# A change to a kernel

A Trainium2 kernel in Tile for eight cores. Each change is traced through the code before it is run; then its result is given, and at the end why.

## The inputs

From the reference program:

~~~python
D_MODEL = 2048
BATCH = 1
SEQ = 256
DEPTH = 1
PLE_DIM = 256
ATTN_HEADS = 8
ATTN_HEAD_DIM = 128
ATTN_BLOCK = 128
MLSTM_HEADS = 4
MLSTM_QK_DIM = 128
MLSTM_V_DIM = 256
MLSTM_CHUNK = 64
CONV_WIDTH = 4
ATTN_WIDTH = ATTN_HEADS * ATTN_HEAD_DIM
MLSTM_QK_WIDTH = MLSTM_HEADS * MLSTM_QK_DIM
MLSTM_WIDTH = MLSTM_HEADS * MLSTM_V_DIM
MIX_WIDTH = ATTN_WIDTH + MLSTM_WIDTH
D_FF = -(-8 * D_MODEL // (3 * 256)) * 256
IN_WIDTHS = (ATTN_WIDTH, ATTN_WIDTH, ATTN_WIDTH, ATTN_HEADS,
             MLSTM_QK_WIDTH, MLSTM_QK_WIDTH, MLSTM_WIDTH, MLSTM_HEADS, MLSTM_HEADS, MLSTM_WIDTH)
IN_COLS = sum(IN_WIDTHS)
EPS = 1e-6
kernel_name = 'fox_mlstm_parallel_hybrid_block'
_first_inputs = setup_float32
_narrow_inputs = setup_float32
~~~

The reference program's inputs, by name, type and shape, before any split over the cores:

~~~text
x: bfloat16 [1, 256, 2048]
p: bfloat16 [1, 1, 256, 256]
w_norm_mix: bfloat16 [1, 2048]
w_in: bfloat16 [1, 2048, 6160]
fox_f_bias: bfloat16 [1, 8]
q_norm_w: bfloat16 [1, 128]
k_norm_w: bfloat16 [1, 128]
mlstm_conv_w: bfloat16 [1, 4, 1024]
mlstm_conv_b: bfloat16 [1, 1024]
mlstm_i_bias: bfloat16 [1, 4]
mlstm_f_bias: bfloat16 [1, 4]
mlstm_out_norm_w: bfloat16 [1, 1024]
w_out: bfloat16 [1, 2048, 2048]
w_norm_ffn: bfloat16 [1, 2048]
w_ffn_gate: bfloat16 [1, 2048, 5632]
w_ffn_up: bfloat16 [1, 2048, 5632]
w_ffn_down: bfloat16 [1, 5632, 2048]
w_norm_ple: bfloat16 [1, 2048]
w_ple_gate: bfloat16 [1, 2048, 2048]
w_ple_proj: bfloat16 [1, 256, 2048]
w_ple_post_norm: bfloat16 [1, 2048]
~~~

## The kernel

This version passes the check below. Parts that the changes do not touch are left out, as marked.

~~~python
import concourse.bass as bass
from concourse import mybir
from concourse.replica_groups import get_hbm_peer
BF = mybir.dt.bfloat16
F32 = mybir.dt.float32
ALU = mybir.AluOpType
ACTF = mybir.ActivationFunctionType
AX = mybir.AxisListType
GROUPS = [list(range(8))]
EPS = 1e-6
QS = 128 ** -0.5
BIG = 1e30
D = 2048
NFF = 704
def input_shard_spec():
    c = ("core_a", "core_b", "hbm")
    q = ("hbm", "core_a", "core_b")
    pair = ("core_a", "core_b")
    return {
        "x": (None, None, "hbm"),
        "w_norm_mix": (None, "hbm"),
        "w_in": (None, "hbm", None),
# ... lines 23 to 36 left out
class InOrder:
    def __init__(self, tc, eng):
        self.tc, self.eng, self.last, self.on = tc, eng, None, True
    def __getattr__(self, name):
        fn = getattr(self.eng, name)
        def call(*a, **k):
            one = fn(*a, **k)
            ins = getattr(one, "ins", None)
            if ins is not None:
                if self.on and self.last is not None:
                    self.tc.add_manual_dep(ins, self.last, mybir.DependencyInfo(mybir.DependencyClass.NoSync,
                                                                                mybir.DependencyReason.DATA))
                self.last = ins.name
            return one
        return call
def kernel(tc, ins, outs):
    nc = tc.nc
    out = outs[0][0]
    V, A, PE, GP, SP = nc.vector, nc.scalar, nc.tensor, nc.gpsimd, nc.sync
    with tc.sbuf_pool(name="sb", bufs=1) as sb, tc.sbuf_pool(name="wk", bufs=2) as wk, tc.sbuf_pool(name="ov", bufs=1) as ov, \
            tc.psum_pool(name="ps", bufs=6) as ps, tc.psum_pool(name="pt", bufs=2) as pt:
        def T(name, shape, dt=F32):
            return sb.tile(shape, dt, name=name)
        def O(name, kb, shape, dt=F32):
            return ov.tile(shape, dt, name=name, offset=int(kb * 1024))
        def P(name, shape=(128, 512), dt=F32):
            return ps.tile(list(shape), dt, name=name, tag="acc")
        def PT(name, shape, dt=BF):
            return pt.tile(list(shape), dt, name=name, tag="tp")
        mm = PE.matmul
        tsl = [slice(0, 128), slice(128, 256)]
        rvg = T("rvg", [128, 8])
        rvq = [T(f"rvq{t}", [128, 2, 1, 128]) for t in range(2)]
        rvm = [T(f"rvm{t}", [128, 2, 128]) for t in range(2)]
        rvv = [T(f"rvv{t}", [128, 3, 128]) for t in range(2)]
        rvo = [T(f"rvo{t}", [128, 1, 128]) for t in range(2)]
        m1 = [T(f"m1{h}", [128, 256], BF) for h in range(2)]
        e1 = [T(f"e1{h}", [128, 8, 256], BF) for h in range(2)]
        m2 = [T(f"m2{h}", [128, 258 + 4 * h], BF) for h in range(2)]
        e2 = [T(f"e2{h}", [128, 8, 258 + 4 * h], BF) for h in range(2)]
        m3 = [T(f"m3{h}", [128, 8, 256], BF) for h in range(2)]
        e3 = [e1[h][:, :, 0:256] for h in range(2)]
        m4 = [T(f"m4{h}", [128, 258 + 2 * h], BF) for h in range(2)]
        m5 = [T(f"m5{h}", [128, 256], BF) for h in range(2)]
        shared = [rvg[:]] + [r[:] for r in rvq + rvm + rvv + rvo + e1 + e2]
        with tc.collective(replica_groups=GROUPS, shared_outs=shared, sems=21) as cc:
            body(tc, ins, out, T, O, P, PT, wk, cc, rvg, rvq, rvm, rvv, rvo, m1, e1, m2, e2, m3, e3, m4, m5)
def body(tc, ins, out, T, O, P, PT, wk, cc, rvg, rvq, rvm, rvv, rvo, m1, e1, m2, e2, m3, e3, m4, m5):
    nc = tc.nc
    GP, SP = nc.gpsimd, nc.sync
    V, A, PE = (InOrder(tc, e) for e in (nc.vector, nc.scalar, nc.tensor))
    mm = PE.matmul
    tsl = [slice(0, 128), slice(128, 256)]
    def swap(i, dst, src, ns=1500):
        for arm in tc.SwitchCoreId([mybir.EngineType.Pool]):
            pr = get_hbm_peer(arm.pa)
            cc.remote_dma(dst, src, remote_sem=cc.sems[i], pid=pr.peer_pid, routing_id=pr.peer_routing_id,
                          dma_engine_mask=pr.peer_dma_mask)
        cc.wait_inc(cc.sems[i], 16, acquire=[dst], expected_ns=ns)
    hist = []
    NOSYNC = mybir.DependencyInfo(mybir.DependencyClass.NoSync, mybir.DependencyReason.DATA)
    SYNC = mybir.DependencyInfo(mybir.DependencyClass.Sync, mybir.DependencyReason.DATA)
    def bulk(dst, src, after=None, depth=3):
        one = SP.dma_start(out=dst, in_=src)
        if hist:
            tc.add_manual_dep(one.ins, hist[-1], NOSYNC)
        if len(hist) >= depth:
            tc.add_manual_dep(one.ins, hist[-depth], SYNC)
        if after is not None:
            tc.add_manual_dep(one.ins, after, SYNC)
        hist.append(one.ins.name)
    xsrc = ins["x"][0].rearrange("(t p) d -> p t d", p=128)
    x = O("x", 24, [128, 2, 1024], BF)
    prm = T("prm", [8, 128], BF)
    bias = T("bias", [128, 3], BF)
    prm2 = T("prm2", [12, 128], BF)
    A.dma_start(out=prm[:], in_=ins["w_norm_mix"][0].rearrange("(k p) -> k p", p=128))
    for t in range(2):
        SP.dma_start(out=x[:, t, :], in_=xsrc[:, t, :])
    pid = SP.partition_id()
    j2 = pid // 2
    pidA = nc.scalar.partition_id()
    bA, oA = (pidA + 1) % 2, pidA % 2
    pidV = nc.vector.partition_id()
    jV = pidV // 2
    nc.scalar.preload_act_table_set("natural_log_exp_and_others")
    wsrc = ins["w_in"][0].rearrange("(k p) c -> p k c", p=128)
    wb = {}
    woff = {"aq": 0, "ak": 4, "mq": 8, "mk": 10, "mv": 12, "av": 16, "mo": 20}
    wg = T("wg", [128, 8, 4], BF)
    for nm, off, n in (("aq", j2 * 256, 256), ("ak", j2 * 256 + 1024, 256), ("mq", j2 * 128 + 3080, 128),
                       ("mk", j2 * 128 + 3592, 128), ("mv", j2 * 256 + 4104, 256), ("av", j2 * 256 + 2048, 256),
                       ("mo", j2 * 256 + 5136, 256)):
        wb[nm] = O("w_" + nm, woff[nm], [128, 8, n], BF)
        bulk(wb[nm][:], wsrc[:, :, bass.ds(off, n)])
        if nm == "aq":
            for i, goff in enumerate((pid + 3072, j2 + 5132, j2 + 5128, j2 * 2 + (pid + 1) % 2 + 3072)):
                SP.dma_start(out=wg[:, :, i:i + 1], in_=wsrc[:, :, bass.ds(goff, 1)])
    pin = T("pin", [128, 2, 256], BF)
    bulk(pin[:], ins["p"][0, 0].rearrange("(t p) d -> p t d", p=128))
    wpp = T("wpp", [128, 2, 256], BF)
    bulk(wpp[:], ins["w_ple_proj"][0].rearrange("(k p) c -> p k c", p=128))
    wo = T("wo", [128, 16, 256], BF)
    wosrc = ins["w_out"][0].rearrange("(k p) c -> p k c", p=128)
    rows = T("rows", [128, 3, 256], BF)
    gsrc = ins["w_ffn_gate"][0].rearrange("(k p) c -> p k c", p=128)
    usrc = ins["w_ffn_up"][0].rearrange("(k p) c -> p k c", p=128)
    wgu = []
    for c0, n in ((0, 384), (384, 320)):
        wgu.append(T(f"wgu{len(wgu)}", [128, 16, 2, n], BF))
    def load_gu(i, k, **how):
        c0, n = ((0, 384), (384, 320))[i]
        bulk(wgu[i][:, k:k + 4, 0, :], gsrc[:, k:k + 4, c0:c0 + n], **how)
        bulk(wgu[i][:, k:k + 4, 1, :], usrc[:, k:k + 4, c0:c0 + n])
    ident = T("ident", [128, 128])
    with tc.high_priority():
        GP.memset(ident[:], 1.0)
        GP.affine_select(ident[:], ident[:], pattern=[[-1, 128]], compare_op=ALU.is_equal, fill=0.0, base=0,
                         channel_multiplier=1)
    identb = T("identb", [128, 128], BF)
# ... lines 157 to 179 left out
    for s_ in range(2):
# ... lines 181 to 191 left out
    GP.memset(maskb[:], 0.0)
    GP.affine_select(maskb[:], maskb[:], pattern=[[-1, 128]], compare_op=ALU.is_ge, fill=-BIG, base=0,
                     channel_multiplier=1)
    up = T("up", [128, 2, 259], BF)
    GP.memset(up[:], 0.0)
    wu = P("wu")
    for i in range(8):
        mm(wu[:, 0:128], identb[:], identb[:], start=True, stop=True)
    prp = PT("prp", [128, 33])
    PE.transpose(prp[:, 0:8], prm[0:8, :], identb[0:8, 0:8])
    wcol = T("wcol", [128, 8])
    V.tensor_copy(wcol[:], prp[:, 0:8])
    ssx = T("ssx", [128, 2])
    V.scalar_tensor_tensor(m3[0][:, 0:4, :].rearrange("p a b -> p (a b)"), x[:, 0, :], 1.0, x[:, 0, :], ALU.mult, ALU.mult, accum_out=ssx[:, 0:1])
    xhi = O("xhi", 28, [128, 8, 256], BF)
    xlo = O("xlo", 32, [128, 8, 256], BF)
    for i in range(2):
        tp = PT("xt", [128, 4, 256])
        for t in range(2):
            for k in range(4):
                kk = 4 * i + k
                PE.transpose(tp[:, k, tsl[t]], x[:, t, kk * 128:(kk + 1) * 128], identb[:])
        for k in range(4):
            kk = 4 * i + k
            A.activation(xhi[:, kk, :], tp[:, k, :], ACTF.Copy, scale=wcol[:, kk:kk + 1])
        for k in range(4):
            kk = 4 * i + k
            V.scalar_tensor_tensor(xlo[:, kk, :], tp[:, k, :], wcol[:, kk:kk + 1], xhi[:, kk, :], ALU.mult,
                                   ALU.subtract)
    A.activation(m3[1][:, 0:4, :].rearrange("p a b -> p (a b)"), x[:, 1, :], ACTF.Square, accum_out=ssx[:, 1:2])
    V.tensor_scalar(nuext[:], uext[:], -1.0, None, op0=ALU.mult)
    sg = T("sg", [128, 2, 4])
    gpd = {}
    def proj_gates():
        gp = P("gp")
        for xx in (xhi, xlo):
            if xx is xlo:
                yield
            for t in range(2):
                for k in range(8):
                    mm(gp[:, 4 * t:4 * t + 4], xx[:, k, tsl[t]], wg[:, k, :], start=(t == 0 and xx is xhi and k == 0),
                       stop=(t == 1 and xx is xlo and k == 7))
        gpv = gpd[0] = gp[:, 0:8].rearrange("p (t c) -> p t c", t=2)
        V.tensor_copy(sg[:, :, 0:1], gpv[:, :, 3:4])
        V.tensor_copy(sg[:, :, 1:3], gpv[:, :, 1:3])
        V.tensor_copy(sg[:, :, 3:4], ssx[:].rearrange("p (t c) -> p t c", c=1))
        swap(0, rvg[:], sg[:].rearrange("p t c -> p (t c)"))
    psq, psm, psv, pso = {}, {}, {}, {}
    def proj_qk(t, i):
        nm = ("aq", "ak")[i]
        if i == 0:
            psq[t] = P("p_qk", [128, 2, 2, 128])
        p_ = psq[t]
        for xx in (xhi, xlo):
            for h in range(2):
                for k in range(8):
                    mm(p_[:, i, h, :], wb[nm][:, k, h * 128:(h + 1) * 128], xx[:, k, tsl[t]],
                       start=(i == 0 and h == 0 and xx is xhi and k == 0), stop=(i == 1 and h == 1 and xx is xlo and k == 7))
                if i == 1 and h == 1 and xx is xlo:
                    s_ = wk.tile([128, 2, 1, 128], F32, name="sq_")
                    A.copy(s_[:], p_[:, :, bass.ds(bA, 1), :])
                    swap(1 + 4 * t, rvq[t][:], s_[:])
                    o_ = psq[t] = wk.tile([128, 2, 1, 128], F32, name="oq_")
                    A.copy(o_[:], p_[:, :, bass.ds(oA, 1), :])
                yield
    def proj_mqk(t):
        p_ = psm[t] = P("p_mqk", [128, 2, 128])
        for i, nm in enumerate(("mq", "mk")):
            for k in range(8):
                mm(p_[:, i, :], wb[nm][:, k, :], xhi[:, k, tsl[t]], start=(k == 0), stop=(k == 7))
            if i == 1:
                s_ = wk.tile([128, 2, 128], F32, name="sm_")
                A.copy(s_[:], p_[:])
                swap(2 + 4 * t, rvm[t][:], s_[:])
            yield
    def proj_v(t):
        p_ = P("p_v", [128, 2, 2, 128])
        for i, nm in enumerate(("mv", "av")):
            for k in range(8):
                mm(p_[:, i, :, :].rearrange("p h c -> p (h c)"), xhi[:, k, tsl[t]], wb[nm][:, k, :], start=(k == 0), stop=(k == 7))
                if k == 3:
                    yield
            if i == 1:
                b_ = psv[t] = wk.tile([128, 2, 2, 1, 128], F32, name="vb_")
                A.copy(b_[:, 0], p_[:, :, bass.ds(bA, 1), :])
                A.copy(b_[:, 1], p_[:, :, bass.ds(oA, 1), :])
                swap(3 + 4 * t, rvv[t][:], b_[:].rearrange("p a b o c -> p (a b o) c")[:, 0:3, :])
            yield
    def proj_o(t):
        p_ = pso[t] = P("p_o", [128, 2, 128])
        for k in range(8):
            mm(p_[:].rearrange("p h c -> p (h c)"), xhi[:, k, tsl[t]], wb["mo"][:, k, :], start=(k == 0), stop=(k == 7))
            if k == 3:
                yield
        s_ = wk.tile([128, 1, 128], F32, name="so_")
        A.copy(s_[:], p_[:, bass.ds(bA, 1), :])
        swap(4 + 4 * t, rvo[t][:], s_[:], None)
        o_ = pso[t] = wk.tile([128, 1, 128], F32, name="oo_")
        A.copy(o_[:], p_[:, bass.ds(oA, 1), :])
        yield
# ... lines 292 to 295 left out
    def params():
        prp2 = PT("prp2", [128, 33])
        PE.transpose(prp2[:, 0:12], prm2[:], identb[0:12, 0:12])
        V.tensor_copy(pc[:], prp2[:, 0:12])
        V.tensor_scalar(wqs[:], pc[:, 0:1], QS, None, op0=ALU.mult)
        V.tensor_scalar(hcb[:], pc[:, 10:12], -1.0, None, op0=ALU.mult)
        for j in range(8):
            V.tensor_scalar(dg[:, j, :], identb[:], pc[:, 2 + j:3 + j], None, op0=ALU.mult)
# ... lines 304 to 311 left out
    def gates():
        rv = rvg[:].rearrange("p (t c) -> p t c", t=2)
        V.tensor_tensor(msx[:].rearrange("p (t c) -> p t c", c=1), ssx[:].rearrange("p (t c) -> p t c", c=1), rv[:, :, 3:4], ALU.add)
        V.tensor_scalar(msx[:], msx[:], 1.0 / D, EPS, op0=ALU.mult, op1=ALU.add)
        lnx = T("lnx", [128, 2])
        A.activation(lnx[:], msx[:], ACTF.Ln)
        A.activation(rstd[:], lnx[:], ACTF.Exp, scale=-0.5)
        gs_ = T("gsum", [128, 2, 3])
        V.tensor_tensor(gs_[:], gpd[0][:, :, 0:3], rv[:, :, 0:3], ALU.add)
        V.tensor_scalar(emsx[:], msx[:], EPS, None, op0=ALU.mult)
        for t in range(2):
            V.scalar_tensor_tensor(gt[:, t, :], gs_[:, t, :], rstd[:, t:t + 1], bias[:], ALU.mult, ALU.add)
        V.tensor_scalar(nrstd[:], rstd[:], -1.0, None, op0=ALU.mult)
        gab = T("gab", [128, 2, 2])
        A.activation(gab[:], gt[:, :, 0:2], ACTF.Abs)
        gex = T("gex", [128, 2, 2])
        A.activation(gex[:], gab[:], ACTF.Exp, scale=-1.0)
        gln = T("gln", [128, 2, 2])
        A.activation(gln[:], gex[:], ACTF.Ln, bias=1.0)
        for t in range(2):
            V.tensor_scalar(dgr[:, t, :], ident[:], rstd[:, t:t + 1], None, op0=ALU.mult)
            V.tensor_scalar(dge[:, t, :], ident[:], emsx[:, t:t + 1], None, op0=ALU.mult)
        V.scalar_tensor_tensor(lf[:], gt[:, :, 0:2], 0.0, gln[:], ALU.min, ALU.subtract)
    def bc(ap):
        return ap.to_broadcast([128, 128])
    rrow = T("rrow", [128, 256])
    acol = T("acol", [128, 2])
# ... lines 339 to 341 left out
    tmp = {}
    wt = [T("wt0", [128, 1, 128]), T("wt1", [128, 2, 128])]
    def rowscale():
        rrp = P("rrp")
        for t in range(2):
            mm(rrp[:, tsl[t]], ones[:], dgr[:, t, :], start=True, stop=True)
        V.tensor_copy(rrow[:], rrp[:, 0:256])
    ftot = T("ftot", [128, 3])
    def mgates(t):
        ap_ = P("arp")
        f_ = lambda s: bc(lf[:, s, 1:2])
        a, fr = ap_[:, 0:128], ap_[:, 128:256]
        mm(a, f_(t), nuext[:, 0:128], start=True, stop=False)
        mm(a, bc(gt[:, t, 2:3]), ident[:], start=False, stop=True)
        mm(fr, f_(t), uext[:, 0:128], start=True, stop=True)
        mm(ap_[:, 256:257], uext[:, 0:128], lf[:, t, 1:2], start=True, stop=True)
        if t == 0:
            V.tensor_copy(ftot[:, 0:1], fr[:, 127:128])
        V.tensor_tensor(acol[:, t:t + 1], gt[:, t, 2:3], ap_[:, 256:257], ALU.subtract)
        tmp["ar", t] = ap_
        mr = mrow[:, tsl[t]]
        if t == 0:
            V.tensor_tensor_scan(mr, a, zrow[:], 0.0, ALU.max, ALU.max)
            V.tensor_tensor(ftot[:, 1:2], ftot[:, 0:1], mrow[:, 127:128], ALU.add)
            V.tensor_tensor(ftot[:, 2:3], ftot[:, 0:1], acol[:, 0:1], ALU.add)
        else:
            V.tensor_tensor_scan(mr, a, ftot[:, 0:1].to_broadcast([128, 128]), ftot[:, 1:2], ALU.max, ALU.max)
        V.tensor_tensor(enm[0:1, tsl[t]], fr[0:1, :], mr[0:1, :], ALU.add)
    def mgates2(t):
        mr = mrow[:, tsl[t]]
        ap_ = tmp["ar", t]
        A.activation(enm[0:1, tsl[t]], enm[0:1, tsl[t]], ACTF.Exp, scale=-1.0)
        if t == 1:
            A.activation(wt[1][:, 0, :], mr, ACTF.Exp, scale=-1.0, bias=ftot[:, 2:3])
        V.tensor_tensor(wt[t][:, t, :], mr, maskp[:], ALU.add)
        A.activation(wt[t][:, t, :], wt[t][:, t, :], ACTF.Exp, scale=-1.0, bias=acol[:, t:t + 1])
        mm(ap_[:, 260:261], enm[0:1, tsl[t]], ones[0:1, 0:1], start=True, stop=True)
        V.tensor_copy(enc[:, t:t + 1], ap_[:, 260:261])
    def put_stat(m, c, s_):
        V.tensor_copy(m[:, c:c + 1], s_)
        V.tensor_tensor(m[:, c + 1:c + 2], s_, m[:, c:c + 1], ALU.subtract)
    qk = T("qk", [128, 2, 256])
    def qkn1(t):
        qr = tmp["qr", t] = wk.tile([128, 2, 128], F32, name="qr")
        V.tensor_tensor(qr[:].rearrange("p i (o c) -> p i o c", o=1), psq[t][:], rvq[t][:], ALU.add)
        tmp["gate"] = V.last
        sq = wk.tile([128, 2, 128], BF, name="sq")
        A.activation(sq[:], qr[:], ACTF.Square)
        qp = tmp["qp", t] = P("qp", [128, 2, 128])
        for i in range(2):
            mm(qp[:, i, :], ones[:], dge[:, t, :], start=True, stop=False)
            mm(qp[:, i, :], onesb[:], sq[:, i, :], start=False, stop=True)
    def qkn2(t):
        qr, qp = tmp["qr", t], tmp["qp", t]
        rq = wk.tile([128, 2, 128], F32, name="rq")
        A.activation(rq[:], qp[:], ACTF.Ln)
        A.activation(rq[:], rq[:], ACTF.Exp, scale=-0.5)
        for i in range(2):
            V.scalar_tensor_tensor(qk[:, i, tsl[t]], qr[:, i, :], wqs[:] if i == 0 else pc[:, 1:2], rq[:, i, :],
                                   ALU.mult, ALU.mult)
# ... lines 402 to 405 left out
    def xslice():
        V.tensor_copy(xs[:], x[:, :, bass.ds(jV * 256, 256)])
    def v_sum(t):
        b_ = psv[t][:].rearrange("p a b o c -> p (a b o) c")
        vs = wk.tile([128, 3, 128], F32, name="vs")
        V.tensor_tensor(vs[:, 1:3, :], b_[:, 2:4, :], rvv[t][:, 0:2, :], ALU.add)
        V.tensor_tensor(vs[:, 0, :], b_[:, 0, :], rvv[t][:, 2, :], ALU.add)
        A.activation(vm[:, t, 0:256], vs[:, 0:2, :], ACTF.Copy, scale=rstd[:, t:t + 1])
        A.activation(va[:, t, :], vs[:, 2, :], ACTF.Copy, scale=rstd[:, t:t + 1])
    atn = {}
    def lg1(t):
        n = 128 * (t + 1)
        lp = tmp["lp", t] = P("lp")
        mm(lp[:, 0:n], bc(lf[:, 0, 0:1]), nuext[:, 0:n], start=True, stop=False)
        if t == 1:
            mm(lp[:, 128:256], bc(lf[:, 1, 0:1]), nuext[:, 0:128], start=False, stop=False)
        mm(lp[:, t * 128:n], identb[:], maskb[:], start=False, stop=False)
        mm(lp[:, 0:n], qk[:, 0, tsl[t]], qk[:, 1, 0:n], start=False, stop=True)
    def lg2(t):
        n = 128 * (t + 1)
        lp = tmp["lp", t]
        nmx = wk.tile([128, 1], F32, name="nmx")
        V.tensor_reduce(nmx[:], lp[:, 0:n], axis=AX.X, op=ALU.max, negate=True)
        pr = wk.tile([128, 256], F32, name="pr")
        rs = wk.tile([128, 1], F32, name="rs")
        A.activation(pr[:, 0:n], lp[:, 0:n], ACTF.Exp, bias=nmx[:], accum_out=rs[:])
        V.reciprocal(rs[:], rs[:])
        pb = wk.tile([128, 256], BF, name="pb")
        V.tensor_scalar(pb[:, 0:n], pr[:, 0:n], rs[:], None, op0=ALU.mult)
        atn[t] = pb
    def attn_pt(t):
        pb = atn[t]
        ptt = PT("ptt", [128, 2, 128])
        for s in range(t + 1):
            PE.transpose(ptt[:, s, :], pb[:, s * 128:(s + 1) * 128], identb[:])
        pbt = wk.tile([128, 2, 128], BF, name="pbt")
        V.tensor_copy(pbt[:, 0:t + 1, :], ptt[:, 0:t + 1, :])
        atn[t] = pbt
    def attn_pv(t):
        pbt = atn[t]
        op = P("op")
        for s in range(t + 1):
            mm(op[:, 0:128], va[:, s, :], pbt[:, s, :], start=(s == 0), stop=(s == t))
        A.copy(m1[t][:, 0:128], op[:, 0:128])
    mqk = T("mqk", [128, 2, 256], BF)
    st = [T("st0", [128, 1, 128]), T("st1", [128, 2, 128])]
    def cv1(t):
        us = wk.tile([128, 2, 128], F32, name="us")
        V.tensor_tensor(us[:], psm[t][:], rvm[t][:], ALU.add)
        V.tensor_tensor(up[:, :, 3 + 128 * t:131 + 128 * t], us[:], rrow[:, tsl[t]].rearrange("p (o c) -> p o c", o=1).to_broadcast([128, 2, 128]), ALU.mult)
    def cvz(t):
        zp = tmp["zp", t] = P("zp", [128, 2, 128])
        for i in range(2):
            for j in range(4):
                mm(zp[:, i, :], dg[:, 4 * i + j, :], up[:, i, j + 128 * t:j + 128 * t + 128], start=(j == 0), stop=(j == 3))
    def cv2(t):
        zp = tmp["zp", t]
        th = tmp["th", t] = wk.tile([128, 2, 128], F32, name="th")
        for i in range(2):
            A.activation(th[:, i, :], zp[:, i, :], ACTF.Exp, scale=-1.0, bias=hcb[:, i:i + 1])
        V.tensor_scalar(th[:], th[:], 1e18, None, op0=ALU.min)
        A.activation(th[:], th[:], ACTF.Ln, bias=1.0)
        A.activation(th[:], th[:], ACTF.Exp, scale=-1.0)
    def cv3(t):
        zp, th = tmp["zp", t], tmp["th", t]
        for i in range(2):
            V.scalar_tensor_tensor(mqk[:, i, tsl[t]], zp[:, i, :], pc[:, 10 + i:11 + i], th[:, i, :], ALU.add, ALU.mult)
    def scores(t):
        sp = P("sp", [128, 2, 128])
        for s in range(t + 1):
            mm(sp[:, s, :], mqk[:, 1, tsl[s]], mqk[:, 0, tsl[t]], start=True, stop=True)
        V.scalar_tensor_tensor(st[t][:], sp[:, 0:t + 1, :], QS, wt[t][:], ALU.mult, ALU.mult)
    def nd1(t):
        nd = tmp["nd", t] = P("nd")
        for s in range(t + 1):
            mm(nd[:, 0:257], st[t][:, s, :], vm[:, s, :], start=(s == 0), stop=(s == t))
    def nd2(t):
        nd = tmp["nd", t]
        hd = wk.tile([128, 8], F32, name="hd")
        V.tensor_scalar(hd[:, 0:1], nd[:, 256:257], -1.0, enc[:, t:t + 1], op0=ALU.mult, op1=ALU.max)
        V.tensor_tensor(hd[:, 1:2], nd[:, 256:257], hd[:, 0:1], ALU.max)
        V.reciprocal(hd[:, 2:3], hd[:, 1:2])
        hsq = wk.tile([128, 256], F32, name="hsq", tag="junk")
        A.activation(hsq[:], nd[:, 0:256], ACTF.Square, scale=hd[:, 2:3], accum_out=hd[:, 3:4])
        A.activation(hd[:, 4:5], hd[:, 3:4], ACTF.Ln, scale=1.0 / 256, bias=epsc[:])
        A.activation(hd[:, 5:6], hd[:, 4:5], ACTF.Exp, scale=-0.5)
        V.tensor_tensor(hd[:, 6:7], hd[:, 2:3], hd[:, 5:6], ALU.mult)
        g = tmp["g", t] = wk.tile([128, 128], BF, name="g")
        V.scalar_tensor_tensor(g[:], nd[:, 128:256], hd[:, 6:7], tmp["mog", t][:], ALU.mult, ALU.mult)
    def og1(t):
        mog = tmp["mog", t] = wk.tile([128, 128], F32, name="mog")
        V.tensor_tensor(mog[:].rearrange("p (o c) -> p o c", o=1), pso[t][:], rvo[t][:], ALU.add)
    def og2(t):
        mog = tmp["mog", t]
        A.activation(mog[:], mog[:], ACTF.Exp, scale=nrstd[:, t:t + 1])
        V.tensor_scalar(mog[:], mog[:], 1e18, None, op0=ALU.min)
        A.activation(mog[:], mog[:], ACTF.Ln, bias=1.0)
        A.activation(mog[:], mog[:], ACTF.Exp, scale=-1.0)
        V.tensor_tensor(mog[:], mog[:], onw[:], ALU.mult)
    def mout(t):
        gT = PT("gT", [128, 128])
        PE.transpose(gT[:], tmp["g", t][:], identb[:])
        V.tensor_copy(m1[t][:, 128:256], gT[:])
    er = T("er", [128, 2, 256])
    def ebranch():
        ptp = PT("ptp", [128, 2, 256])
        for t in range(2):
            for k in range(2):
                PE.transpose(ptp[:, k, tsl[t]], pin[:, t, k * 128:(k + 1) * 128], identb[:])
        pT = T("pT", [128, 2, 256], BF)
        A.copy(pT[:], ptp[:])
        for t in range(2):
            ep = P("ep")
            for k in range(2):
                mm(ep[:, 0:256], pT[:, k, tsl[t]], wpp[:, k, :], start=(k == 0), stop=(k == 1))
            A.copy(er[:, t, :], ep[:, 0:256])
            junk2 = wk.tile([128, 256], F32, name="junk2", tag="junk")
            ess = wk.tile([128, 1], F32, name="ess")
            A.activation(junk2[:], er[:, t, :], ACTF.Square, accum_out=ess[:])
            put_stat(m2[1], 258 + 2 * t, ess[:])
    def bcast(i, dst, src):
        cc.remote_dma_broadcast_einops(dst, src, remote_sem=cc.sems[9 + i], repeat="R p f -> S p R f")
        cc.wait_inc(cc.sems[9 + i], 16, acquire=[dst])
    def a2a(i, dst, src):
        n_ = cc.remote_dma_broadcast_einops(dst, src[:], remote_sem=cc.sems[9 + i], rearrange="R p S f -> S p R f")
        cc.wait_inc(cc.sems[9 + i], n_, acquire=[dst])
    def kslot(e, k):
        kb = k // 2
        return e[:, (kb % 4) * 2 + kb // 4, (k % 2) * 128:(k % 2) * 128 + 128]
    def qblk(r):
        return (r % 2) * 4 + r // 2
    def stat(name, ap, cnt, n_, act_=False, after=None):
        r = T(name, [128, n_])
        V.tensor_scalar(r[:], ap, 1.0 / cnt, EPS, op0=ALU.mult, op1=ALU.add)
        if act_:
            A.activation(r[:], r[:], ACTF.Ln)
            A.activation(r[:], r[:], ACTF.Exp, scale=-0.5)
        else:
            one = GP.tensor_tensor(r[:], r[:], nhalf[:, 0:n_], ALU.pow)
            if after is not None:
                tc.add_manual_dep(one.ins, after.ins.name, NOSYNC)
        return r
    x2 = T("x2", [128, 2, 256])
    x2h = T("x2h", [128, 2, 256], BF)
    x2l = T("x2l", [128, 2, 256], BF)
    rb = T("rb", [128, 2, 128])
    def half_out(h):
        e = e1[h]
        pa = tmp["pa", h] = P("pa")
        mm(pa[:, 0:256], identb[:], xs[:, h, :], start=True, stop=False)
        for r in range(8):
            mm(pa[:, 0:256], e[:, r, 0:128], wo[:, r, :], start=False, stop=False)
            got = PE.last
        for r in range(8):
            mm(pa[:, 0:256], e[:, r, 128:256], wo[:, 8 + r, :], start=False, stop=(r == 7))
        return got
    def send_x2(h):
        pa = tmp["pa", h]
        tail = send_norm(pa[:, 0:256], rows[:, 0, :], m2[h], True)
        yield
        tail()
        bcast(2 + h, e2[h][:], m2[h][:])
        A.copy(x2[:, h, :], pa[:, 0:256])
        V.tensor_copy(x2h[:, h, :], x2[:, h, :])
        V.tensor_tensor(x2l[:, h, :], x2[:, h, :], x2h[:, h, :], ALU.subtract)
    def send_norm(src, wrow, m, split=False):
        xw = wk.tile([128, 256], BF, name="xw")
        V.tensor_tensor(xw[:], src, wrow, ALU.mult)
        junk3 = wk.tile([128, 256], F32, name="junk3", tag="junk")
        ss = wk.tile([128, 1], F32, name="ss")
        A.activation(junk3[:], src, ACTF.Square, accum_out=ss[:])
        put_stat(m, 256, ss[:])
        def tail():
            tp = PT("tp2", [128, 256])
            for i in range(2):
                PE.transpose(tp[:, i * 128:(i + 1) * 128], xw[:, i * 128:(i + 1) * 128], identb[:])
            V.tensor_copy(m[:, 0:256], tp[:])
# ... lines 583 to 585 left out
    def rowstat(name, e, after=None):
        s = wk.tile([128, 1], F32, name="s_" + name)
        V.tensor_reduce(s[:], e[:, :, 256:258], axis=AX.XY, op=ALU.add)
        return stat(name, s[:], D, 1, after=after)
    act = O("act", 24, [128, 2, 6, 128], BF)
    def gu_scale(h):
        r2 = rowstat(f"r2{h}", e2[h])
        dgx = tmp["dgx", h] = wk.tile([128, 128], F32, name="dgx")
        V.tensor_scalar(dgx[:], ident[:], r2[:], None, op0=ALU.mult)
    def gu_scale2(h):
        rp = P("rp")
        mm(rp[:, 0:128], ones[:], tmp["dgx", h][:], start=True, stop=True)
        V.tensor_copy(rb[:, h, :], rp[:, 0:128])
    def eweight():
        for t in range(2):
            ess = wk.tile([128, 1], F32, name="ess2")
            V.tensor_reduce(ess[:], e2[1][:, :, 258 + 2 * t:260 + 2 * t], axis=AX.XY, op=ALU.add)
            re = stat(f"re{t}", ess[:], D, 1)
            V.tensor_scalar(re[:], re[:], 0.5, None, op0=ALU.mult)
            V.scalar_tensor_tensor(er[:, t, :], er[:, t, :], re[:], rows[:, 2, :], ALU.mult, ALU.mult)
    def gu_out(h, j, gu):
        gs = wk.tile([128, 2, 128], F32, name="gs")
        sl = wk.tile([128, 128], F32, name="sl")
        V.tensor_tensor(gs[:], gu[:], rb[:, h:h + 1, :].to_broadcast([128, 2, 128]), ALU.mult)
        A.activation(sl[:], gs[:, 0, :], ACTF.Silu)
        V.tensor_tensor(act[:, h, j, :], sl[:], gs[:, 1, :], ALU.mult)
    def gu_head(h):
        e = e2[h]
        gu_scale(h)
        first = None
        for j in range(3):
            gu = P("gu", [128, 2, 128])
            for i in range(2):
                for k in range(16):
                    mm(gu[:, i, :], wgu[0][:, k, i, j * 128:(j + 1) * 128], kslot(e, k), start=(k == 0), stop=(k == 15))
                if j == 1 and i == 0:
                    gu_scale2(h)
                    gu_out(h, 0, first)
                yield
            if j == 0:
                first = gu
            else:
                gu_out(h, j, gu)
    def gu_last(h):
        e = e2[h]
        w = wgu[1][:].rearrange("p k i c -> p k (i c)")
        gs = wk.tile([128, 5, 128], F32, name="gs5", bufs=1)
        sl = wk.tile([128, 3, 128], F32, name="sl3", bufs=1)
        for i0, i1 in ((0, 2), (2, 5)):
            gu = P("gu", [128, i1 - i0, 128])
            for i in range(i0, i1):
                for k in range(16):
                    mm(gu[:, i - i0, :], w[:, k, i * 128:(i + 1) * 128], kslot(e, k), start=(k == 0), stop=(k == 15))
                yield
            V.tensor_tensor(gs[:, i0:i1, :], gu[:], rb[:, h:h + 1, :].to_broadcast([128, i1 - i0, 128]), ALU.mult)
            if i0 == 0:
                A.activation(sl[:, 0:2, :], gs[:, 0:2, :], ACTF.Silu)
            else:
                A.activation(sl[0:64, 2, :], gs[0:64, 2, :], ACTF.Silu)
        lo, hi = slice(0, 64), slice(64, 128)
        for n, (gp_, gi, up_, ui) in enumerate(((lo, 0, hi, 2), (hi, 0, lo, 3), (lo, 1, hi, 3), (hi, 1, lo, 4), (lo, 2, hi, 4))):
            V.tensor_tensor(act[gp_, h, 3 + n // 2, :], sl[gp_, gi, :], gs[up_, ui, :], ALU.mult)
    def down(h, c):
        dp = P("dp")
        for j in range(6):
            kk = 128 if j < 5 else 64
            mm(dp[:], act[0:kk, h, j, :], wd[0:kk, j, c * 512:(c + 1) * 512], start=(j == 0), stop=(j == 5))
        b = c // 2
        j0 = 2 * (c % 2)
        dst = m3[h][:].rearrange("p (j b) f -> p b j f", b=2)[:, b, j0:j0 + 2, :]
        src = dp[:].rearrange("p (j f) -> p j f", j=2)
# ... lines 657 to 678 left out
    def x3_piece(p):
# ... lines 680 to 686 left out
        xw = wk.tile([128, 128], BF, name="xw3")
        V.tensor_tensor(xw[:], xp[:, 0:128], rows[:, 1, c], ALU.mult)
        junk = wk.tile([128, 128], F32, name="junk4", tag="junk")
        ss = wk.tile([128, 1], F32, name="ss4")
        A.activation(junk[:], xp[:, 0:128], ACTF.Square, accum_out=ss[:])
        tp = PT("tp3", [128, 128])
        PE.transpose(tp[:], xw[:], identb[:])
        put_stat(m4[1], o + 128, ss[:])
        V.tensor_copy(m4[1][:, o:o + 128], tp[:])
        bcast((7, 11)[p], e2[1][:, :, o:o + 130], m4[1][:, o:o + 130])
        A.copy(x3[:, 1, c], xp[:, 0:128])
    ple = {}
    def ple_piece(p):
        e = e2[1]
        if p == 0:
            ple[0] = P("zp3")
        zp = ple[0]
        o = p * 130
        for kb in range(8):
            r = (kb % 4) * 2 + kb // 4
            mm(zp[:, 0:256], e[:, r, o:o + 128], wpg[:, 2 * kb + p, :], start=(p == 0 and kb == 0), stop=(p == 1 and kb == 7))
        V.tensor_reduce(ss3[:, p:p + 1], e[:, :, o + 128:o + 130], axis=AX.XY, op=ALU.add)
    def ple_end():
        sm = T("sm3", [128, 1])
        V.tensor_tensor(sm[:], ss3[:, 0:1], ss3[:, 1:2], ALU.add)
        r3 = stat("r31", sm[:], D, 1)
        V.tensor_scalar(r3[:], r3[:], 0.5, None, op0=ALU.mult)
        V.tensor_tensor(x3[:, 1, :], x3[:, 1, :], er[:, 1, :], ALU.add)
        tg = wk.tile([128, 256], F32, name="tg")
        for p in range(2):
# ... lines 717 to 732 left out
    def half_ple(h):
# ... lines 734 to 739 left out
        tg = wk.tile([128, 256], F32, name="tg")
# ... lines 741 to 743 left out
    def send_out(h):
        bcast(8 + h, e1[h][:], m5[h][:])
        for b in range(2):
            eng = SP if b == 0 else A
            eng.dma_start(out=out[h * 128:(h + 1) * 128, b * 1024:(b + 1) * 1024].rearrange("p (j f) -> p j f", j=4),
                          in_=e1[h][:].rearrange("p (j b) f -> p b j f", b=2)[:, b, :, 0:256])
    def run(g):
        for _ in g:
            pass
    def second():
        for g in (proj_qk(1, 0), proj_qk(1, 1), proj_mqk(1), proj_v(1), proj_o(1)):
            yield from g
    rest = second()
    def fill(n):
        for _ in range(n):
            next(rest, None)
    V.on = A.on = False
    gq, gg = proj_qk(0, 0), proj_gates()
    next(gq)
    next(gq)
    next(gg)
    run(gq)
    run(gg)
    run(proj_qk(0, 1))
    gates()
    params()
    run(proj_mqk(0))
    run(proj_v(0))
    rowscale()
    run(proj_o(0))
    qkn1(0)
    cv1(0)
    cvz(0)
    mgates(0)
    PE.on = False
    V.on = True
    xslice()
    V.on = False
    gate = tmp["gate"]
    for i in range(2):
        bulk(wo[:, 8 * i:8 * i + 8, :], wosrc[:, 8 * i:8 * i + 8, :], after=gate if i == 0 else None)
    for i, nm in enumerate(("w_norm_ffn", "w_norm_ple", "w_ple_post_norm")):
        bulk(rows[:, i, :], ins[nm][0:1, :].partition_broadcast(128))
    load_gu(0, 0)
    load_gu(0, 4)
    qkn2(0)
    cv2(0)
    fill(1)
    lg1(0)
    mgates2(0)
    lg2(0)
    fill(3)
    cv3(0)
    v_sum(0)
    scores(0)
    og1(0)
    og2(0)
    fill(2)
    attn_pt(0)
    nd1(0)
    nd2(0)
    fill(2)
    attn_pv(0)
    mout(0)
    bcast(0, e1[0][:], m1[0][:])
    fill(2)
    mgates(1)
    fill(30)
    got = half_out(0)
    load_gu(0, 8, after=got)
    load_gu(0, 12)
    run(send_x2(0))
    got = V.last
    for k in range(0, 16, 4):
        load_gu(1, k, after=got if k == 0 else None)
    qkn1(1)
    cv1(1)
    cvz(1)
    qkn2(1)
    cv2(1)
    lg1(1)
    mgates2(1)
    lg2(1)
    cv3(1)
    v_sum(1)
    og1(1)
    og2(1)
    scores(1)
    attn_pt(1)
    gA = gu_head(0)
    next(gA)
    nd1(1)
    attn_pv(1)
    nd2(1)
    next(gA)
    mout(1)
    bcast(1, e1[1][:], m1[1][:])
    one = nc.scalar.preload_act_table_set("silu_and_others")
    tc.add_manual_dep(one.ins, A.last, NOSYNC)
    wd = O("wd", 0, [128, 6, D], BF)
    dsrc = ins["w_ffn_down"][0]
    for i in range(5):
        bulk(wd[:, i, :], dsrc[i * 128:(i + 1) * 128, :])
    bulk(wd[0:64, 5, :], dsrc[640:704, :])
    wpg = O("wpg", 28, [128, 16, 256], BF)
    pgsrc = ins["w_ple_gate"][0].rearrange("(k p) c -> p k c", p=128)
    for i in range(2):
        bulk(wpg[:, 8 * i:8 * i + 8, :], pgsrc[:, 8 * i:8 * i + 8, :])
    PE.on = True
    next(gA)
    ebranch()
    next(gA)
    next(gA)
    run(gA)
    gA = gu_last(0)
    half_out(1)
    sx = send_x2(1)
    next(sx)
    next(gA)
    run(sx)
    run(gA)
    gB = gu_head(1)
    next(gB)
    next(gB)
    eweight()
    run(gB)
    run(gu_last(1))
    for c in range(4):
        down(0, c)
    a2a(4, e3[0], m3[0])
    run(down_piece(0))
    gx = half_x3(0)
    next(gx)
    dn = down_piece(1)
    next(dn)
    run(gx)
    run(dn)
    x3_piece(0)
    half_ple(0)
# ... lines 883 to 891 left out
~~~

## The check

Each version is built for the chip and then run in the instruction-level simulator with its race detector on. The run must end, and the outputs must be finite and agree with the reference within bounds. A version can fail by a data race, a semaphore race, a deadlock, NaN or inf, wrong values, a read of memory that it has not written, or a refusal by the build. The simulator fills memory that was never written with NaN and refuses most reads of bytes that still belong to an earlier tile. Tile gives a tile its slot at its first write; tiles of one tag take their slots in the order in which the code first writes them, while other ready work may be reordered; a deadlock over slots is found when the kernel is built.

## Change 1, to the kernel above

~~~diff
--- before.py
+++ after.py
@@ -54,13 +54,15 @@
     out = outs[0][0]
     V, A, PE, GP, SP = nc.vector, nc.scalar, nc.tensor, nc.gpsimd, nc.sync
     with tc.sbuf_pool(name="sb", bufs=1) as sb, tc.sbuf_pool(name="wk", bufs=2) as wk, tc.sbuf_pool(name="ov", bufs=1) as ov, \
-            tc.psum_pool(name="ps", bufs=6) as ps, tc.psum_pool(name="pt", bufs=2) as pt:
+            tc.psum_pool(name="ps", bufs=5) as ps, tc.psum_pool(name="pq", bufs=1) as pq, tc.psum_pool(name="pt", bufs=2) as pt:
         def T(name, shape, dt=F32):
             return sb.tile(shape, dt, name=name)
         def O(name, kb, shape, dt=F32):
             return ov.tile(shape, dt, name=name, offset=int(kb * 1024))
         def P(name, shape=(128, 512), dt=F32):
             return ps.tile(list(shape), dt, name=name, tag="acc")
+        def PQ(name, shape=(128, 512), dt=F32):
+            return pq.tile(list(shape), dt, name=name, tag="own")
         def PT(name, shape, dt=BF):
             return pt.tile(list(shape), dt, name=name, tag="tp")
         mm = PE.matmul
@@ -80,8 +82,8 @@
         m5 = [T(f"m5{h}", [128, 256], BF) for h in range(2)]
         shared = [rvg[:]] + [r[:] for r in rvq + rvm + rvv + rvo + e1 + e2]
         with tc.collective(replica_groups=GROUPS, shared_outs=shared, sems=21) as cc:
-            body(tc, ins, out, T, O, P, PT, wk, cc, rvg, rvq, rvm, rvv, rvo, m1, e1, m2, e2, m3, e3, m4, m5)
-def body(tc, ins, out, T, O, P, PT, wk, cc, rvg, rvq, rvm, rvv, rvo, m1, e1, m2, e2, m3, e3, m4, m5):
+            body(tc, ins, out, T, O, P, PQ, PT, wk, cc, rvg, rvq, rvm, rvv, rvo, m1, e1, m2, e2, m3, e3, m4, m5)
+def body(tc, ins, out, T, O, P, PQ, PT, wk, cc, rvg, rvq, rvm, rvv, rvo, m1, e1, m2, e2, m3, e3, m4, m5):
     nc = tc.nc
     GP, SP = nc.gpsimd, nc.sync
     V, A, PE = (InOrder(tc, e) for e in (nc.vector, nc.scalar, nc.tensor))
@@ -96,7 +98,7 @@
     hist = []
     NOSYNC = mybir.DependencyInfo(mybir.DependencyClass.NoSync, mybir.DependencyReason.DATA)
     SYNC = mybir.DependencyInfo(mybir.DependencyClass.Sync, mybir.DependencyReason.DATA)
-    def bulk(dst, src, after=None, depth=3):
+    def bulk(dst, src, after=None, depth=5):
         one = SP.dma_start(out=dst, in_=src)
         if hist:
             tc.add_manual_dep(one.ins, hist[-1], NOSYNC)
@@ -110,9 +112,9 @@
     prm = T("prm", [8, 128], BF)
     bias = T("bias", [128, 3], BF)
     prm2 = T("prm2", [12, 128], BF)
-    A.dma_start(out=prm[:], in_=ins["w_norm_mix"][0].rearrange("(k p) -> k p", p=128))
-    for t in range(2):
-        SP.dma_start(out=x[:, t, :], in_=xsrc[:, t, :])
+    SP.dma_start(out=x[:, 0, :], in_=xsrc[:, 0, :])
+    nc.scalar.dma_start(out=x[:, 1, :], in_=xsrc[:, 1, :])
+    nc.scalar.dma_start(out=prm[:], in_=ins["w_norm_mix"][0].rearrange("(k p) -> k p", p=128))
     pid = SP.partition_id()
     j2 = pid // 2
     pidA = nc.scalar.partition_id()
@@ -123,19 +125,22 @@
     wsrc = ins["w_in"][0].rearrange("(k p) c -> p k c", p=128)
     wb = {}
     woff = {"aq": 0, "ak": 4, "mq": 8, "mk": 10, "mv": 12, "av": 16, "mo": 20}
-    wg = T("wg", [128, 8, 4], BF)
-    for nm, off, n in (("aq", j2 * 256, 256), ("ak", j2 * 256 + 1024, 256), ("mq", j2 * 128 + 3080, 128),
-                       ("mk", j2 * 128 + 3592, 128), ("mv", j2 * 256 + 4104, 256), ("av", j2 * 256 + 2048, 256),
-                       ("mo", j2 * 256 + 5136, 256)):
+    wg = T("wg", [128, 8, 16], BF)
+    def load_in(nm, off, n, parts, **how):
         wb[nm] = O("w_" + nm, woff[nm], [128, 8, n], BF)
-        bulk(wb[nm][:], wsrc[:, :, bass.ds(off, n)])
-        if nm == "aq":
-            for i, goff in enumerate((pid + 3072, j2 + 5132, j2 + 5128, j2 * 2 + (pid + 1) % 2 + 3072)):
-                SP.dma_start(out=wg[:, :, i:i + 1], in_=wsrc[:, :, bass.ds(goff, 1)])
+        m = 8 // parts
+        for i in range(parts):
+            bulk(wb[nm][:, i * m:(i + 1) * m, :], wsrc[:, i * m:(i + 1) * m, bass.ds(off, n)], **(how if i == 0 else {}))
+    load_in("aq", j2 * 256, 256, 2)
+    for i, goff in enumerate((3072, 5128)):
+        SP.dma_start(out=wg[:, :, 8 * i:8 * i + 8], in_=wsrc[:, :, goff:goff + 8])
+    load_in("ak", j2 * 256 + 1024, 256, 2)
+    load_in("mq", j2 * 128 + 3080, 128, 2)
+    load_in("mk", j2 * 128 + 3592, 128, 2)
+    load_in("mv", j2 * 256 + 4104, 256, 2)
+    load_in("av", j2 * 256 + 2048, 256, 2)
     pin = T("pin", [128, 2, 256], BF)
-    bulk(pin[:], ins["p"][0, 0].rearrange("(t p) d -> p t d", p=128))
     wpp = T("wpp", [128, 2, 256], BF)
-    bulk(wpp[:], ins["w_ple_proj"][0].rearrange("(k p) c -> p k c", p=128))
     wo = T("wo", [128, 16, 256], BF)
     wosrc = ins["w_out"][0].rearrange("(k p) c -> p k c", p=128)
     rows = T("rows", [128, 3, 256], BF)
@@ -144,10 +149,12 @@
     wgu = []
     for c0, n in ((0, 384), (384, 320)):
         wgu.append(T(f"wgu{len(wgu)}", [128, 16, 2, n], BF))
-    def load_gu(i, k, **how):
+    def load_gu(i, k):
         c0, n = ((0, 384), (384, 320))[i]
-        bulk(wgu[i][:, k:k + 4, 0, :], gsrc[:, k:k + 4, c0:c0 + n], **how)
-        bulk(wgu[i][:, k:k + 4, 1, :], usrc[:, k:k + 4, c0:c0 + n])
+        bulk(wgu[i][:, k:k + 2, 0, :], gsrc[:, k:k + 2, c0:c0 + n])
+        bulk(wgu[i][:, k:k + 2, 1, :], usrc[:, k:k + 2, c0:c0 + n])
+    def load_row(i, nm):
+        bulk(rows[:, i, :], ins[nm][0:1, :].partition_broadcast(128))
     ident = T("ident", [128, 128])
     with tc.high_priority():
         GP.memset(ident[:], 1.0)
@@ -205,15 +212,22 @@
     V.scalar_tensor_tensor(m3[0][:, 0:4, :].rearrange("p a b -> p (a b)"), x[:, 0, :], 1.0, x[:, 0, :], ALU.mult, ALU.mult, accum_out=ssx[:, 0:1])
     xhi = O("xhi", 28, [128, 8, 256], BF)
     xlo = O("xlo", 32, [128, 8, 256], BF)
+    xt = []
     for i in range(2):
         tp = PT("xt", [128, 4, 256])
         for t in range(2):
             for k in range(4):
                 kk = 4 * i + k
                 PE.transpose(tp[:, k, tsl[t]], x[:, t, kk * 128:(kk + 1) * 128], identb[:])
+        xt.append(tp)
         for k in range(4):
             kk = 4 * i + k
-            A.activation(xhi[:, kk, :], tp[:, k, :], ACTF.Copy, scale=wcol[:, kk:kk + 1])
+            if k % 2 == 0:
+                A.activation(xhi[:, kk, :], tp[:, k, :], ACTF.Copy, scale=wcol[:, kk:kk + 1])
+            else:
+                V.tensor_scalar(xhi[:, kk, :], tp[:, k, :], wcol[:, kk:kk + 1], None, op0=ALU.mult)
+    for i in range(2):
+        tp = xt[i]
         for k in range(4):
             kk = 4 * i + k
             V.scalar_tensor_tensor(xlo[:, kk, :], tp[:, k, :], wcol[:, kk:kk + 1], xhi[:, kk, :], ALU.mult,
@@ -221,7 +235,7 @@
     A.activation(m3[1][:, 0:4, :].rearrange("p a b -> p (a b)"), x[:, 1, :], ACTF.Square, accum_out=ssx[:, 1:2])
     V.tensor_scalar(nuext[:], uext[:], -1.0, None, op0=ALU.mult)
     sg = T("sg", [128, 2, 4])
-    gpd = {}
+    go = T("go", [128, 2, 1])
     def proj_gates():
         gp = P("gp")
         for xx in (xhi, xlo):
@@ -229,18 +243,20 @@
                 yield
             for t in range(2):
                 for k in range(8):
-                    mm(gp[:, 4 * t:4 * t + 4], xx[:, k, tsl[t]], wg[:, k, :], start=(t == 0 and xx is xhi and k == 0),
+                    mm(gp[:, 16 * t:16 * t + 16], xx[:, k, tsl[t]], wg[:, k, :], start=(t == 0 and xx is xhi and k == 0),
                        stop=(t == 1 and xx is xlo and k == 7))
-        gpv = gpd[0] = gp[:, 0:8].rearrange("p (t c) -> p t c", t=2)
-        V.tensor_copy(sg[:, :, 0:1], gpv[:, :, 3:4])
-        V.tensor_copy(sg[:, :, 1:3], gpv[:, :, 1:3])
+        gpv = gp[:, 0:32].rearrange("p (t c) -> p t c", t=2)
+        V.tensor_copy(sg[:, :, 0:1], gpv[:, :, bass.ds(jV * 2 + (pidV + 1) % 2, 1)])
+        V.tensor_copy(sg[:, :, 1:2], gpv[:, :, bass.ds(jV + 12, 1)])
+        V.tensor_copy(sg[:, :, 2:3], gpv[:, :, bass.ds(jV + 8, 1)])
         V.tensor_copy(sg[:, :, 3:4], ssx[:].rearrange("p (t c) -> p t c", c=1))
         swap(0, rvg[:], sg[:].rearrange("p t c -> p (t c)"))
+        V.tensor_copy(go[:], gpv[:, :, bass.ds(pidV, 1)])
     psq, psm, psv, pso = {}, {}, {}, {}
     def proj_qk(t, i):
         nm = ("aq", "ak")[i]
         if i == 0:
-            psq[t] = P("p_qk", [128, 2, 2, 128])
+            psq[t] = (P, PQ)[t]("p_qk", [128, 2, 2, 128])
         p_ = psq[t]
         for xx in (xhi, xlo):
             for h in range(2):
@@ -255,12 +271,12 @@
                     A.copy(o_[:], p_[:, :, bass.ds(oA, 1), :])
                 yield
     def proj_mqk(t):
-        p_ = psm[t] = P("p_mqk", [128, 2, 128])
+        p_ = P("p_mqk", [128, 2, 128])
         for i, nm in enumerate(("mq", "mk")):
             for k in range(8):
                 mm(p_[:, i, :], wb[nm][:, k, :], xhi[:, k, tsl[t]], start=(k == 0), stop=(k == 7))
             if i == 1:
-                s_ = wk.tile([128, 2, 128], F32, name="sm_")
+                s_ = psm[t] = wk.tile([128, 2, 128], F32, name="sm_")
                 A.copy(s_[:], p_[:])
                 swap(2 + 4 * t, rvm[t][:], s_[:])
             yield
@@ -317,7 +333,8 @@
         A.activation(lnx[:], msx[:], ACTF.Ln)
         A.activation(rstd[:], lnx[:], ACTF.Exp, scale=-0.5)
         gs_ = T("gsum", [128, 2, 3])
-        V.tensor_tensor(gs_[:], gpd[0][:, :, 0:3], rv[:, :, 0:3], ALU.add)
+        V.tensor_tensor(gs_[:, :, 0:1], go[:], rv[:, :, 0:1], ALU.add)
+        V.tensor_tensor(gs_[:, :, 1:3], sg[:, :, 1:3], rv[:, :, 1:3], ALU.add)
         V.tensor_scalar(emsx[:], msx[:], EPS, None, op0=ALU.mult)
         for t in range(2):
             V.scalar_tensor_tensor(gt[:, t, :], gs_[:, t, :], rstd[:, t:t + 1], bias[:], ALU.mult, ALU.add)
@@ -551,7 +568,7 @@
     rb = T("rb", [128, 2, 128])
     def half_out(h):
         e = e1[h]
-        pa = tmp["pa", h] = P("pa")
+        pa = tmp["pa", h] = PQ("pa")
         mm(pa[:, 0:256], identb[:], xs[:, h, :], start=True, stop=False)
         for r in range(8):
             mm(pa[:, 0:256], e[:, r, 0:128], wo[:, r, :], start=False, stop=False)
@@ -612,20 +629,21 @@
     def gu_head(h):
         e = e2[h]
         gu_scale(h)
-        first = None
+        held = []
         for j in range(3):
             gu = P("gu", [128, 2, 128])
+            held.append(gu)
             for i in range(2):
                 for k in range(16):
                     mm(gu[:, i, :], wgu[0][:, k, i, j * 128:(j + 1) * 128], kslot(e, k), start=(k == 0), stop=(k == 15))
-                if j == 1 and i == 0:
+                    if k == 7:
+                        yield
+                if j == 2 and i == 0:
                     gu_scale2(h)
-                    gu_out(h, 0, first)
+                    gu_out(h, 0, held[0])
+                    gu_out(h, 1, held[1])
                 yield
-            if j == 0:
-                first = gu
-            else:
-                gu_out(h, j, gu)
+        gu_out(h, 2, held[2])
     def gu_last(h):
         e = e2[h]
         w = wgu[1][:].rearrange("p k i c -> p k (i c)")
@@ -636,6 +654,8 @@
             for i in range(i0, i1):
                 for k in range(16):
                     mm(gu[:, i - i0, :], w[:, k, i * 128:(i + 1) * 128], kslot(e, k), start=(k == 0), stop=(k == 15))
+                    if k == 7:
+                        yield
                 yield
             V.tensor_tensor(gs[:, i0:i1, :], gu[:], rb[:, h:h + 1, :].to_broadcast([128, i1 - i0, 128]), ALU.mult)
             if i0 == 0:
@@ -699,7 +719,7 @@
     def ple_piece(p):
         e = e2[1]
         if p == 0:
-            ple[0] = P("zp3")
+            ple[0] = PQ("zp3")
         zp = ple[0]
         o = p * 130
         for kb in range(8):
@@ -758,113 +778,122 @@
         for _ in range(n):
             next(rest, None)
     V.on = A.on = False
+    def step(g, n):
+        for _ in range(n):
+            next(g, None)
     gq, gg = proj_qk(0, 0), proj_gates()
-    next(gq)
-    next(gq)
-    next(gg)
+    step(gq, 2)
+    step(gg, 1)
+    fill(2)
     run(gq)
     run(gg)
     run(proj_qk(0, 1))
     gates()
     params()
     run(proj_mqk(0))
-    run(proj_v(0))
+    gv = proj_v(0)
+    step(gv, 3)
     rowscale()
-    run(proj_o(0))
     qkn1(0)
+    run(gv)
     cv1(0)
     cvz(0)
-    mgates(0)
-    PE.on = False
+    gate = tmp["gate"]
+    load_in("mo", j2 * 256 + 5136, 256, 2, after=gate)
     V.on = True
     xslice()
     V.on = False
-    gate = tmp["gate"]
-    for i in range(2):
-        bulk(wo[:, 8 * i:8 * i + 8, :], wosrc[:, 8 * i:8 * i + 8, :], after=gate if i == 0 else None)
-    for i, nm in enumerate(("w_norm_ffn", "w_norm_ple", "w_ple_post_norm")):
-        bulk(rows[:, i, :], ins[nm][0:1, :].partition_broadcast(128))
-    load_gu(0, 0)
-    load_gu(0, 4)
+    for i in range(4):
+        bulk(wo[:, 4 * i:4 * i + 4, :], wosrc[:, 4 * i:4 * i + 4, :])
+    load_row(0, "w_norm_ffn")
+    for k in range(0, 16, 2):
+        load_gu(0, k)
+    bulk(pin[:], ins["p"][0, 0].rearrange("(t p) d -> p t d", p=128))
+    bulk(wpp[:], ins["w_ple_proj"][0].rearrange("(k p) c -> p k c", p=128))
+    for k in range(0, 16, 2):
+        load_gu(1, k)
+    load_row(1, "w_norm_ple")
+    load_row(2, "w_ple_post_norm")
+    mgates(0)
     qkn2(0)
     cv2(0)
-    fill(1)
     lg1(0)
-    mgates2(0)
-    lg2(0)
-    fill(3)
+    go_ = proj_o(0)
+    step(go_, 1)
     cv3(0)
     v_sum(0)
     scores(0)
+    run(go_)
+    mgates2(0)
+    lg2(0)
     og1(0)
     og2(0)
+    nd1(0)
+    fill(1)
+    attn_pt(0)
+    nd2(0)
+    fill(1)
+    attn_pv(0)
     fill(2)
-    attn_pt(0)
-    nd1(0)
-    nd2(0)
-    fill(2)
-    attn_pv(0)
     mout(0)
     bcast(0, e1[0][:], m1[0][:])
-    fill(2)
     mgates(1)
-    fill(30)
-    got = half_out(0)
-    load_gu(0, 8, after=got)
-    load_gu(0, 12)
-    run(send_x2(0))
-    got = V.last
-    for k in range(0, 16, 4):
-        load_gu(1, k, after=got if k == 0 else None)
+    fill(5)
+    half_out(0)
+    sx = send_x2(0)
+    next(sx)
     qkn1(1)
+    run(sx)
     cv1(1)
     cvz(1)
     qkn2(1)
+    fill(2)
+    mgates2(1)
     cv2(1)
     lg1(1)
-    mgates2(1)
+    fill(10)
     lg2(1)
     cv3(1)
     v_sum(1)
     og1(1)
     og2(1)
+    gA = gu_head(0)
+    step(gA, 1)
     scores(1)
+    step(gA, 1)
     attn_pt(1)
-    gA = gu_head(0)
-    next(gA)
+    step(gA, 1)
     nd1(1)
     attn_pv(1)
     nd2(1)
-    next(gA)
+    step(gA, 4)
     mout(1)
     bcast(1, e1[1][:], m1[1][:])
     one = nc.scalar.preload_act_table_set("silu_and_others")
     tc.add_manual_dep(one.ins, A.last, NOSYNC)
     wd = O("wd", 0, [128, 6, D], BF)
     dsrc = ins["w_ffn_down"][0]
-    for i in range(5):
-        bulk(wd[:, i, :], dsrc[i * 128:(i + 1) * 128, :])
-    bulk(wd[0:64, 5, :], dsrc[640:704, :])
+    for i in range(6):
+        kk = 128 if i < 5 else 64
+        for c in range(2):
+            bulk(wd[0:kk, i, c * 1024:(c + 1) * 1024], dsrc[i * 128:i * 128 + kk, c * 1024:(c + 1) * 1024])
     wpg = O("wpg", 28, [128, 16, 256], BF)
     pgsrc = ins["w_ple_gate"][0].rearrange("(k p) c -> p k c", p=128)
-    for i in range(2):
-        bulk(wpg[:, 8 * i:8 * i + 8, :], pgsrc[:, 8 * i:8 * i + 8, :])
-    PE.on = True
-    next(gA)
+    for i in range(4):
+        bulk(wpg[:, 4 * i:4 * i + 4, :], pgsrc[:, 4 * i:4 * i + 4, :])
+    step(gA, 2)
     ebranch()
-    next(gA)
-    next(gA)
     run(gA)
     gA = gu_last(0)
+    step(gA, 1)
     half_out(1)
     sx = send_x2(1)
     next(sx)
-    next(gA)
+    step(gA, 2)
     run(sx)
     run(gA)
     gB = gu_head(1)
-    next(gB)
-    next(gB)
+    step(gB, 4)
     eweight()
     run(gB)
     run(gu_last(1))
~~~

### Trace

1. The hunks, in diff order.
   - Pools: `ps` goes from 6 to 5 buffers; new `pq` has 1, tag "own"; `pt` stays at 2.
   - `body` gains `PQ`; `bulk` depth goes 3 to 5.
   - The x and prm loads are split over SP and `nc.scalar`.
   - `wg` becomes [128, 8, 16]; `load_in` loads each weight in two parts; "mo", pin and wpp load later.
   - `load_gu` moves two k-blocks per call; `load_row` is new.
   - `xhi` is made half on `A`, half on `V`; the `xlo` loop moves after both `xt` tiles.
   - `proj_gates` uses 16 columns per t with runtime column picks, and a new `go` tile.
   - `psq[1]`, `pa` and `zp3` move to `PQ`; `psm[t]` becomes the SBUF copy `s_`.
   - `gates` adds in two pieces; `gu_head` holds two tiles and yields more; `gu_last` yields more.
   - The driver is reordered: `fill`, `step`, `proj_o`, `mgates2`, `lg2`, `scores` and others move; `PE.on` stays true.

2. PSUM space. 5 + 1 + 2 = 8 tiles of one bank each. `xt` is 4 × 256 × 2 = 2048 bytes, one bank; `p_qk` is 2 × 2 × 128 × 4 = 2048 bytes. The Trainium skill's PSUM page gives 8 banks of 2 KiB per partition, so the pools fit exactly.

3. Both `xt` tiles are now live until the `xlo` loop. The "tp" tag has two slots, and `prp` took one before them. Can the second `xt` get its slot? `prp` is last read by `V.tensor_copy(wcol[:], prp[:, 0:8])`, which depends on no `xt`. The slot therefore frees. `V.tensor_scalar` from PSUM into bf16 SBUF has one tensor input in PSUM and a [P,1] scalar, which VectorE may take.

4. Gate columns. `wg` columns 0..7 come from 3072..3079 and 8..15 from 5128..5135. The old columns were pid+3072, j2+5132, j2+5128 and the peer's attention gate. The new picks are `pidV`, `jV + 12`, `jV + 8` and `jV * 2 + (pidV + 1) % 2`. For core 5, j = 2: own 5, peer 4, then 14 (5134 = 2+5132) and 10 (5130 = 2+5128). These match. Is `pidV` defined by then? `pidV` and `jV` are set well above `proj_gates`.

5. Accumulation in `gp`. `start` is true only at t = 0, xhi, k = 0. The Trainium skill's PSUM page says such a first matmul clears the bits of the whole bank for the quadrants written. The t = 1 columns 16..31 therefore overwrite on their first visit and add afterwards. The interleaved `fill(2)` writes `psq[1]`, a different bank, so nothing clears `gp`'s bits meanwhile.

6. The single `PQ` slot. Is `p_qk` for t = 1 released before `pa` of `half_out(0)`? `second()` yields 4 + 4 + 2 + 4 + 2 = 16 times. The fills before `half_out(0)` are 2, 1, 1, 2 and 5, that is 11. The last read of `p_qk`, `A.copy(o_[:], ...)`, falls in trip 8. It is coded before `half_out(0)` and needs nothing from it. `pa` of half 0 is last read in `send_x2(0)`, run before `half_out(1)`; `pa` of half 1 is read before `zp3`. The tag closes on the printed lines.

7. The producers in trips 9 to 16. `cv1(1)` needs `psm[1]`, set in trip 10, and 11 trips have run. `fill(2)` reaches 13 and `fill(10)` finishes all 16. `v_sum(1)` and `og1(1)` come after that, so `psv[1]` and `pso[1]` exist.

8. "mo" is loaded by `load_in("mo", ..., after=gate)`, coded before `go_ = proj_o(0)`. `gate` is `tmp["gate"]`, set inside `qkn1(0)`, which ran earlier. `wb["mo"]` therefore exists when `proj_o` reads it. Its 4 KiB at 20 to 24 KiB meet neither "av" (16 to 20) nor x (24).

9. Five "acc" slots around the first half. After `cvz(0)`, `zp` is live until `cv3(0)`; then come `arp`, `lp`, `p_o` and `sp`. `qp` is released by `qkn2(0)`, and `p_v` by its copies. At `scores(0)` the long-lived set is `zp`, `arp`, `lp`, `p_o`, `sp`: five at most, and `zp` goes at `cv3(0)`. No sixth tile is needed there before a release.

10. The moved calls for t = 0. The old order was `lg1(0)`, `mgates2(0)`, `lg2(0)`, ..., `scores(0)`. The new order is `lg1(0)`, `step(go_, 1)`, `cv3(0)`, `v_sum(0)`, `scores(0)`, `run(go_)`, `mgates2(0)`, `lg2(0)`. Does `scores(0)` read anything that `mgates2(0)` makes?
    - `scores` ends with `V.scalar_tensor_tensor(st[t][:], sp[:, 0:t + 1, :], QS, wt[t][:], ALU.mult, ALU.mult)`. For t = 0 it reads all of `wt[0]`, shape [128, 1, 128].
    - The writers of `wt[0]` are `V.tensor_tensor(wt[t][:, t, :], mr, maskp[:], ALU.add)` and the `Exp` activation after it, both in `mgates2`.
    - `mgates(0)`, which does run earlier, writes `ftot`, `acol`, `mrow` and `enm`, not `wt`.
    - Could an omitted line initialise it? `wt = [T("wt0", ...), T("wt1", ...)]` stands after the omitted stretches of setup. From there to `scores(0)` every function called is printed, and none writes `wt[0]`.

11. Could the scheduler repair this by running `mgates2(0)` first? Tile records dependencies in the order the code traces accesses. The read in `scores(0)` is traced before any write of `wt0`, so it has no producer; the later writes are only write-after-read against it. At the read, `wt0` has had no first write, hence no slot of its own and no contents. A single-buffer "sb" tile has no earlier iteration to inherit from. This holds on every schedule and every core.

12. The same question for t = 1: `mgates2(1)` stands after the first `fill(2)`, well before `scores(1)`, so `wt[1]` is written first. `nd2(0)` reads `enc[:, 0:1]` after `mgates2(0)`, also in order. Only half 0 is inverted.

13. Remaining places. In `gu_head`, `held[0]` and `held[1]` are read at j = 2, i = 0, after `gu_scale2(h)` writes `rb`; `held[2]` is read last. `gu_scale2`'s `rp` adds a fourth live tile beside the three `gu`. `wd` at 0 to 24 KiB replaces projection weights whose sixteen trips are all traced by then. The bodies of `down_piece`, `half_x3` and `half_ple` are partly left out, and nothing is claimed about them.

14. Weighing. The slot, column and load-order suspicions close on printed lines. The inverted pair does not: `scores(0)` consumes `wt[0]` before `mgates2(0)` first writes it. If the read were let through, NaN would flow into `st[0]`, `nd` and the output, but the first event is the unwritten read itself. The forecast is a failure by reading memory that was never written, with NaN as the runner-up label.

Verdict before the run: it reads memory that it has not written, or goes out of bounds (chance of passing: 3 in 100).

### Result

The version read memory that it had not written, or went out of bounds.

~~~text
concourse.bass_interp.WorkerFailure: Worker process crashed during simulation: 7 (exit code 1), 8 (exit code 1)
Worker 7 raised RuntimeError: Attempt to read data for sbuf tensor wt0_297 (id: 83) accessed memory that's uninitialized
(The other workers' errors are in this exception's `raised`, and on stderr.)
~~~

## Trying a fix

Step 10 found it: `wt0_297` (id 83) is `wt[0]`, read by `scores(0)` before `mgates2(0)` writes it. Workers 7 and 8 crashed; the message quotes only worker 7's error. The repair must trace `mgates2(0)` first; delaying `scores(0)` does that.

~~~diff
--- before.py
+++ after.py
@@ -823,7 +823,7 @@
     cv3(0)
     v_sum(0)
-    scores(0)
     run(go_)
     mgates2(0)
+    scores(0)
     lg2(0)
     og1(0)
~~~

`wt[0]` is then fully written before `scores(0)` reads it, and `st[0]` still precedes `nd1(0)`. No slot is added: `sp` comes after the last uses of `zp`, `p_o` and `arp`. `wt[1]` already has the right order. The remaining risk is a fault hidden by the first: the later driver, with five "acc" slots and `PE.on` true, runs through partly omitted bodies. The printed counts fit, so passing is likely. Chance of passing: 85 in 100.

The patched version passed the check.

The run confirms that tracing `mgates2(0)` before `scores(0)` cures the fault. No chip ran it. The patch gives up one interleave: the matmuls of `scores(0)` no longer stand between the halves of `proj_o(0)`. With `PE.on` true they also follow the `enc` matmul of `mgates2(0)`, whose result they do not need. The five "acc" slots held in this order; no other place needs mending.

## Why change 1 failed

Tile derives dependencies from accesses in traced order, so a read traced before any write of its tile has no producer, and later writes merely follow it. Before the change, `mgates2(0)` was coded ahead of `scores(0)`.

A chip would be harmed: nothing writes `wt[0]` before that read, so `st[0]` would be formed from whatever those bytes of SBUF held, and half 0's mLSTM output would be wrong (not run).

The trace in hindsight. The forecast was right, by the real cause. Steps 10 and 11 decided it.

Step 9 is false in "`zp`, `arp`, `lp`, `p_o`, `sp`: five at most, and `zp` goes at `cv3(0)`" as a simultaneous set: `cv3(0)` is coded before `scores(0)` first writes `sp`, so four are held there: `arp`, `lp`, `p_o`, `sp`. Five slots suffice either way.

Step 10 is false in "stands after the omitted stretches of setup": lines 402 to 405, for one, are left out after `wt`. The printed code alone therefore does not show that no omitted line writes `wt[0]`; the message does, since it finds that tile unwritten at the read.

Step 8 rested on offsets that hold: 4 KiB at 20, x at 24. Step 13 left partly omitted bodies open. The patched version keeps the pools, gate columns and load order, so its pass settles those doubts for the simulator.

To carry over. When a change reorders calls that share tiles through Python closures, list for each moved call the tiles it reads and confirm that a call coded earlier writes them, since Tile orders only what it has already traced.
